# A change to a kernel

A Trainium2 kernel in Tile. Each change is traced through the code before it is run; then its result is given, and at the end why.

## The inputs

From the reference program:

~~~python
D_MODEL = 1024
BATCH = 1
SEQ = 1024
DEPTH = 1
DEC_BATCH = 1
DEC_SEQ = 64
PAST_LEN = 128
CHUNK = 64
PLE_DIM = 256
W_A = D_MODEL
N_BLOCKS_A = 16
BLOCK_A = W_A // N_BLOCKS_A
CONV_W = 4
LRU_C = 8.0
N_HEADS_B = 16
HEAD_DIM = 64
W_B = N_HEADS_B * HEAD_DIM
Q_BLOCK = 128
N_BRANCH = 2
D_IN_TOTAL = 2 * W_A + 4 * W_B + N_HEADS_B + N_BRANCH * D_MODEL
EPS = 1e-6
kernel_name = "hawk_fox_parallel_stream_step"
_drawn_inputs = setup_inputs
def setup_inputs(seed: int = 0) -> dict:
    key = jax.random.key(seed)
    ks = jax.random.split(key, 32)
    f32 = jnp.float32
    nrm = lambda k, shape, s=1.0: (jax.random.normal(k, shape, f32) * s)
    u_a = jax.random.uniform(ks[20], (DEPTH, W_A), f32, minval=0.9, maxval=0.999)
    a0 = u_a ** (1.0 / LRU_C)
    return {
        "x_prompt": nrm(ks[0], (BATCH, SEQ, D_MODEL)),
        "x_sample": nrm(ks[1], (DEC_BATCH, DEC_SEQ, D_MODEL)),
        "p_prompt": nrm(ks[2], (DEPTH, BATCH, SEQ, PLE_DIM)),
        "p_sample": nrm(ks[3], (DEPTH, DEC_BATCH, DEC_SEQ, PLE_DIM)),
        "cache_k": nrm(ks[4], (DEPTH, DEC_BATCH, PAST_LEN, N_HEADS_B, HEAD_DIM)),
        "cache_v": nrm(ks[5], (DEPTH, DEC_BATCH, PAST_LEN, N_HEADS_B, HEAD_DIM)),
        "cache_logf": jax.nn.log_sigmoid(3.0 + nrm(ks[6], (DEPTH, DEC_BATCH, PAST_LEN, N_HEADS_B))),
        "state_h": nrm(ks[7], (DEPTH, DEC_BATCH, W_A), 0.5),
        "state_conv": nrm(ks[8], (DEPTH, DEC_BATCH, CONV_W - 1, W_A)),
        "w_in": nrm(ks[9], (DEPTH, D_MODEL, D_IN_TOTAL), D_MODEL ** -0.5),
        "conv_w": nrm(ks[10], (DEPTH, CONV_W, W_A), 0.5),
        "conv_b": nrm(ks[11], (DEPTH, W_A), 0.01),
        "w_rg_a": nrm(ks[12], (DEPTH, N_BLOCKS_A, BLOCK_A, BLOCK_A), BLOCK_A ** -0.5),
        "b_rg_a": nrm(ks[13], (DEPTH, W_A), 0.01),
        "w_rg_x": nrm(ks[14], (DEPTH, N_BLOCKS_A, BLOCK_A, BLOCK_A), BLOCK_A ** -0.5),
        "b_rg_x": nrm(ks[15], (DEPTH, W_A), 0.01),
        "a_param": jnp.log(a0) - jnp.log1p(-a0),
        "b_f": 3.0 + nrm(ks[16], (DEPTH, N_HEADS_B), 0.5),
        "w_branch": nrm(ks[17], (DEPTH, N_BRANCH, W_A, D_MODEL), W_A ** -0.5),
        "w_o": nrm(ks[18], (DEPTH, D_MODEL, D_MODEL), D_MODEL ** -0.5),
        "g_pre": 1.0 + nrm(ks[19], (DEPTH, D_MODEL), 0.01),
        "g_post": 1.0 + nrm(ks[21], (DEPTH, D_MODEL), 0.01),
        "w_ple_gate": nrm(ks[22], (DEPTH, D_MODEL, D_MODEL), D_MODEL ** -0.5),
        "w_ple_proj": nrm(ks[23], (DEPTH, PLE_DIM, D_MODEL), PLE_DIM ** -0.5),
        "g_ple": 1.0 + nrm(ks[24], (DEPTH, D_MODEL), 0.01),
    }
def setup_inputs(seed=0):
    import zlib
    import numpy as np
    out = dict(_drawn_inputs(seed))
    spreads = {}
    factors = {'cache_logf': 14.419,
     'b_rg_a': 46.096,
     'b_rg_x': 42.548,
     'g_pre': 5.664,
     'g_post': 42.057,
     'g_ple': 64.0,
     'state_conv': 2.946,
     'conv_b': 5.969}
    for name, (base, spread) in spreads.items():
        noise = np.random.default_rng([zlib.crc32(name.encode()), seed]).standard_normal(out[name].shape)
        drawn = base * np.exp(spread * noise) if base else spread * noise
        out[name] = __import__('jax').numpy.asarray(drawn.astype(out[name].dtype))
    for name, factor in factors.items():
        out[name] = (out[name] * factor).astype(out[name].dtype)
    return out
~~~

## The kernel

This version passes the check below. Parts that the changes do not touch are left out, as marked.

~~~python
from collections import deque
import concourse.bass as bass
import concourse.tile as tile
from concourse import mybir
F32 = mybir.dt.float32
F32R = mybir.dt.float32r
AF = mybir.ActivationFunctionType
ALU = mybir.AluOpType
AX = mybir.AxisListType
P = 128
D = 1024
KT = D // P
SEQ = 1024
DEC = 64
T = SEQ + DEC
NBLK = SEQ // P
PAST = 128
NH = 16
HD = 64
NP = NH // 2
PLE = 256
EPS = 1e-6
NEG = -1e30
C_XA, C_GA, C_Q, C_K, C_V, C_GB, C_FL, C_MA, C_MB = (
    0, 1024, 2048, 3072, 4096, 5120, 6144, 6160, 7184)
CH = [(0, 364), (364, 364), (728, 360)]
VCH = [(0, 346), (346, 346), (692, 348)]
W_SC = 1092
GC = 364
LAT_S0, LAT_S1, LAT_T, LAT_V = 2500.0, 3200.0, 2500.0, 1500.0
AHEAD = 4000
WAKE = 32
GA_EARLY = (1, 3, 5)
LN1P = [1.0 / 15, 1.0 / 13, 1.0 / 11, 1.0 / 9, 1.0 / 7, 1.0 / 5, 1.0 / 3]
class Pool:
    def __init__(self, tc, **kw):
        self.guard = tc.tile_pool(**kw)
        self.pool = self.guard.__enter__()
    def tile(self, *a, **kw):
        return self.pool.tile(*a, **kw)
    def close(self):
        self.guard.__exit__(None, None, None)
def hybrid_step(tc, a, o):
    nc = tc.nc
    PSUM = bass.MemoryType.PSUM
    act, dve, pool, pe, sp = nc.scalar, nc.vector, nc.gpsimd, nc.tensor, nc.sync
    def sb(name, bufs=1, side=None):
        kw = {"side": side} if side else {}
        return Pool(tc, name=name, bufs=bufs, reuse_waits="tile", **kw)
    def ps(name, bufs=1):
        return Pool(tc, name=name, bufs=bufs, space=PSUM, reuse_waits="tile")
    def f(ap):
        return ap.bitcast(F32)
    def copy_act(out, in_, scale=1.0):
        act.activation(out=out, in_=in_, func=AF.Copy, scale=scale)
    def sub(eng, out, in0, in1):
        eng.tensor_tensor(out=out, in0=in0, in1=in1, op=ALU.subtract)
    dram = Pool(tc, name="dram", bufs=1, space=bass.MemoryType.DRAM)
    d_rows = dram.tile([NH, 6, SEQ], F32, name="d_rows")
    d_cs = dram.tile([2, NH, PAST + DEC], F32, name="d_cs")
    d_ma = dram.tile([KT, P, T], F32, name="d_ma")
    d_mb = dram.tile([KT, P, T], F32, name="d_mb")
    d_y = dram.tile([NP, P, T], F32, name="d_y")
    d_gb = dram.tile([KT, P, T], F32, name="d_gb")
    d_ga = dram.tile([KT, P, T], F32, name="d_ga")
    d_mix = dram.tile([KT, P, T], F32, name="d_mix")
    cst = sb("cst")
    warm = cst.tile([P, 1], F32, name="warm")
    dve.memset(warm[:, :], 1.0)
    act.activation(out=warm[:, :], in_=warm[:, :], func=AF.Sqrt)
    ident = cst.tile([P, P], F32, name="ident")
# ... lines 72 to 74 left out
    mask = cst.tile([P, P], F32, name="mask")
# ... lines 76 to 78 left out
    mask_s = cst.tile([P, PAST + DEC], F32, name="mask_s")
# ... lines 80 to 84 left out
    head_of = cst.tile([2, P], F32, name="head_of")
# ... lines 86 to 90 left out
    ones = cst.tile([P, PAST + DEC], F32, name="ones")
    pool.memset(ones[:, :], 1.0)
    vt = cst.tile([P, 96], F32, name="vt")
    sp4 = cst.tile([P, KT], F32, name="sp4")
    nsp8 = cst.tile([P, KT], F32, name="nsp8")
    fin = cst.tile([P, 8, KT], F32, name="fin")
    small = sb("small", bufs=2)
    def tiny(n, name, w=1, tag=None):
        return small.tile([P, w], F32, name=name, tag=tag or name)[:n, :]
    def rstd_of(ss, out, scale, tmp=None):
        n = ss.shape[0]
        v, y, t = tmp or [tiny(n, f"r_{c}") for c in "vyt"]
        dve.tensor_scalar(out=v, in0=ss, scalar1=scale, scalar2=EPS, op0=ALU.mult, op1=ALU.add)
        act.activation(out=y, in_=v, func=AF.Sqrt)
        dve.reciprocal(out=y, in_=y)
        dve.tensor_tensor(out=t, in0=y, in1=y, op=ALU.mult)
        dve.tensor_tensor(out=t, in0=t, in1=v, op=ALU.mult)
        dve.tensor_scalar(out=t, in0=t, scalar1=-0.5, scalar2=1.5, op0=ALU.mult, op1=ALU.add)
        dve.tensor_tensor(out=out, in0=y, in1=t, op=ALU.mult)
    def half_log1p_exp_neg_abs(pl, x, w, name):
        e, s, q = (pl.tile([P, w], F32, name=f"{name}_{k}")[:, :] for k in "esq")
# ... lines 112 to 122 left out
    def three(out, ah, al, bh, bl, start, stop):
        pe.matmul(out, ah, bh, start=start, stop=False)
        pe.matmul(out, ah, bl, start=False, stop=False)
        pe.matmul(out, al, bh, start=False, stop=stop)
    def passes(out, pairs):
        for i, ((ah, al), (bh, bl)) in enumerate(pairs):
            three(out, ah, al, bh, bl, i == 0, i == len(pairs) - 1)
    def passes_half(out, pairs):
        n = len(pairs)
        for i, (xhl, (bh, bl)) in enumerate(pairs):
            if i == 0:
                pe.matmul(out, xhl, bh, start=True, stop=False)
            pe.matmul(out[:DEC, :], xhl[:, :DEC], bl, start=False, stop=False)
            if i > 0:
                pe.matmul(out, xhl, bh, start=False, stop=(i == n - 1))
    def panel_steps(pl, wh, wl, xs, evac, chunks=CH):
        for c, (t0, n) in enumerate(chunks):
            acc = pl.tile([P, 512], F32, name="acc", tag="acc")
            for k in range(KT):
                three(acc[:, :n], wh[:, k, :], wl[:, k, :], xs[k][0][:, t0:t0 + n], xs[k][1][:, t0:t0 + n],
                      k == 0, k == KT - 1)
                if k == KT - 1:
                    evac(c, t0, n, acc[:, :n])
                yield
    def run(steps):
        for _ in steps:
            pass
# ... lines 150 to 153 left out
    wpool = sb("wpool", bufs=2)
# ... lines 155 to 167 left out
    def choose():
        if qk_left and may_project[0](qk_left[0]) and len(gates) <= n_gates - 2:
            p = qk_left.popleft()
            ks, qs_ = (w_in[:, c + p * P:c + (p + 1) * P] for c in (C_K, C_Q))
            return [(ks, ("k", p)), (qs_, ("q", p))]
        if gates:
            src, dst = gates.popleft()
            return [(src, ("r", dst))]
        if not qk_left and later:
            return [later.popleft()]
        return []
    def fetch(src, tag):
        raw = wpool.tile([P, KT, P], F32, name="wraw")
        tc.keep_in_program_order(sp.dma_start(raw[:, :, :], src.rearrange("(k p) n -> p k n", p=P)))
        ahead.append([tag, raw, None])
    chosen = deque()
    def look_ahead():
        while len(ahead) < 2:
            if not chosen:
                chosen.extend(choose())
            if not chosen:
                return
            fetch(*chosen.popleft())
    def split_next(eng):
        if ahead and ahead[0][2] is None:
            raw = ahead[0][1]
            wh = wpool.tile([P, KT, P], F32R, name="wh")
            wl = wpool.tile([P, KT, P], F32R, name="wl")
            copy_act(wh[:, :, :], raw[:, :, :])
            sub(eng, wl[:, :, :], raw[:, :, :], f(wh[:, :, :]))
            ahead[0][2] = (wh, wl)
    def panel(eng=None):
        look_ahead()
        if not ahead:
            return None
        split_next(eng or dve)
        tag, _, w = ahead.popleft()
        look_ahead()
        split_next(eng or dve)
        return tag, w
    def spill(dst, t0, n, z):
        s = wpool.tile([P, GC], F32, name="st")
        copy_act(s[:, :n], z)
        act.dma_start(dst[:, t0:t0 + n], s[:, :n])
    mm = ps("mm", bufs=2)
    xpool = sb("xpool")
    XH = [xpool.tile([P, 4, T], F32R, name=f"xh{g}") for g in range(2)]
    XL = [xpool.tile([P, 4, T], F32R, name=f"xl{g}") for g in range(2)]
    xs = [(XH[k // 4][:, k % 4, :], XL[k // 4][:, k % 4, :]) for k in range(KT)]
# ... lines 217 to 220 left out
    fl = flp.tile([P, NBLK + 1, NH], F32, name="fl")
    lp = flp.tile([P, NH], F32, name="lp")
    g_pre = p1.tile([P, D], F32, name="g_pre")
    bf = p1.tile([P, NH], F32, name="bf")
    x_src = [(a["x_prompt"][b * P:(b + 1) * P, :], P, b * P) for b in range(NBLK)]
    x_src.append((a["x_sample"], DEC, SEQ))
    wvh = p1.tile([P, KT, 1040], F32R, name="wvh")
    wvl = p1.tile([P, KT, 1040], F32R, name="wvl")
    wf_raw = p1.tile([P, KT, NH], F32, name="wf_raw")
    xsl = p1.tile([P, KT, P], F32R, name="xsl")
    x_in = []
    x_nm = {}
    def load_x(b):
        src, n, _ = x_src[b]
        t = p1.tile([P, D], F32, name="x_in", tag="x_in", bufs=2)
        sp.dma_start(t[:n, :], src)
        x_in.append(t)
    raws = {}
    def load_wv(k):
        if k in (3, 4):
            raw = wpool.tile([P, KT, P], F32, name="wraw").rearrange("p k n -> p (k n)")
        else:
            raw = p1.tile([P, D], F32, name="wv_raw", tag="wv_raw", bufs=3)
        sp.dma_start(raw[:, :], w_in[k * P:(k + 1) * P, C_V:C_V + D])
        raws[k] = raw
    def split_wv(k):
        raw = raws.pop(k)
        copy_act(wvh[:, k, :D], raw[:, :])
        c = VCH[-1][0] if k else 0
        if k:
            sub(dve, wvl[:, k, :c], raw[:, :c], f(wvh[:, k, :c]))
        sub(pool, wvl[:, k, c:D], raw[:, c:], f(wvh[:, k, c:D]))
    def square_x(b):
        _, n, t0 = x_src[b]
        x = x_in[b]
        xn = p1.tile([P, D], F32, name="xn", tag="xn", bufs=1)
        ss = tiny(n, "ss")
        act.activation(out=xn[:n, :], in_=x[:n, :], func=AF.Square, accum_out=ss)
        x_nm[b] = xn, ss
    def rstd_x(b):
        r = tiny(x_src[b][1], "r_r")
        rstd_of(x_nm[b][1], r, 1.0 / D)
        x_nm[b] = x_nm[b][0], r
    def scale_x(b):
        _, n, _ = x_src[b]
        x = x_in[b]
        xn, r = x_nm[b]
        for c in (slice(0, D // 2), slice(D // 2, D)):
            dve.scalar_tensor_tensor(out=xn[:n, c], in0=x[:n, c], scalar=r, in1=g_pre[:n, c],
                                     op0=ALU.mult, op1=ALU.mult)
        x_nm[b] = xn
    def norm_x(b):
        square_x(b)
        rstd_x(b)
        scale_x(b)
    def turn_x(b):
        _, n, t0 = x_src[b]
        xn = x_nm.pop(b)
        for g in range(2):
            tp = p1t.tile([P, 4, P], F32, name="tp", tag="tp")
# ... lines 281 to 298 left out
    wake = p1t.tile([P, 512], F32, name="wake", tag="tp")
    for _ in range(WAKE):
# ... lines 301 to 320 left out
    vec = p1.tile([96, P], F32, name="vec")
    at = 0
# ... lines 323 to 326 left out
    V_CW, V_CB, V_BA, V_BX, V_AP, V_H0, V_HIST = 0, 32, 40, 48, 56, 64, 72
    pool.memset(fl[:, NBLK, :], 0.0)
    def weights(k, c):
        c0, w = VCH[c]
        return wvh[:, k, c0:c0 + w], wvl[:, k, c0:c0 + w]
    def evac_v(b, c, acc):
        _, n, t0 = x_src[b]
# ... lines 334 to 336 left out
        v_sb = p1.tile([P, VCH[-1][1]], F32, name="v_sb", tag="v_sb", bufs=2)
        copy_act(v_sb[:n, :wv], acc[:n, :wv])
        if b == NBLK:
            lo = p1.tile([DEC, VCH[-1][1]], F32, name="v_lo", tag="v_lo", bufs=1)
# ... lines 341 to 347 left out
    pair = [[p1v.tile([P, 512], F32, name="vacc", tag="vacc") for _ in VCH]]
    pair.append([p1v.tile([P, 512], F32, name="vacc", tag="vacc"),
                 mm.tile([P, 512], F32, name="acc", tag="acc"), mm.tile([P, 512], F32, name="acc", tag="acc")])
    def rows(b, ks):
        for k in ks:
            xh, xl = (t[:, b * P:(b + 1) * P] for t in xs[k])
            for p in range(3):
                for c, (_, w) in enumerate(VCH):
                    wh, wl = weights(k, c)
                    pe.matmul(pair[b][c][:, :w], xl if p == 2 else xh, wl if p == 1 else wh,
                              start=(k == 0 and p == 0), stop=(k == KT - 1 and p == 2))
# ... lines 359 to 374 left out
    for b in range(2, NBLK + 1):
        _, n, t0 = x_src[b]
# ... lines 377 to 380 left out
        for c, (_, w) in enumerate(VCH):
            acc = p1v.tile([P, 512], F32, name="vacc", tag="vacc")
# ... lines 383 to 390 left out
        if b == 2:
            vt_p = p1t.tile([P, 4, P], F32, name="vt_p", tag="tp")
# ... lines 393 to 399 left out
    tri = p1b.tile([P, P], F32, name="tri")
# ... lines 401 to 405 left out
    hl = half_log1p_exp_neg_abs(p1b, fl2, nfl, "ls")
    lf = p1b.tile([P, NBLK + 1, NH], F32, name="lf")
# ... lines 408 to 412 left out
    def gate_panel():
        (_, dst), w = panel()
        run(panel_steps(mm, *w, xs, lambda c, t0, n, z: spill(dst, t0, n, z)))
    gate_panel()
    nb = NBLK * NH
    cum_p = p1t.tile([P, 512], F32, name="cum_p", tag="tp")
    pe.matmul(cum_p[:, :nb], tri[:, :], lf2[:, :nb], start=True, stop=True)
    tot_p = p1v.tile([P, 512], F32, name="tot_p", tag="vacc")
    pe.matmul(tot_p[:, :nb], ones[:, :P], lf2[:, :nb], start=True, stop=True)
    cs_p = p1v.tile([P, 512], F32, name="cs_p", tag="vacc")
    pe.matmul(cs_p[:, :NH], tri[:, :], lp[:, :], start=True, stop=True)
    cs_p2 = p1v.tile([P, 512], F32, name="cs_p2", tag="vacc")
    pe.matmul(cs_p2[:DEC, :NH], ones[:, :DEC], lp[:, :], start=True, stop=False)
    pe.matmul(cs_p2[:DEC, :NH], tri[:DEC, :DEC], lf[:DEC, NBLK, :], start=False, stop=True)
    off = p1b.tile([P, NBLK, NH], F32, name="off")
# ... lines 428 to 430 left out
    cum = p1b.tile([P, NBLK, NH], F32, name="cum")
    cum2 = cum.rearrange("p b h -> p (b h)")
    dve.tensor_tensor(out=cum2, in0=cum_p[:, :nb], in1=off.rearrange("p b h -> p (b h)"), op=ALU.add)
    cs = p1b.tile([P, 2, NH], F32, name="cs")
# ... lines 435 to 437 left out
    for half in range(2):
        ct = p1t.tile([P, 512], F32, name="ct", tag="tp")
        for j in range(4):
            pe.transpose(ct[:NH, j * P:(j + 1) * P], cum[:, half * 4 + j, :], ident[:, :])
        cr = p1b.tile([NH, 6, 512], F32R, name="cr", tag="cr", bufs=2)
# ... lines 443 to 449 left out
    cs_t = p1v.tile([P, 512], F32, name="cs_t", tag="vacc")
    pe.transpose(cs_t[:NH, :PAST], cs[:, 0, :], ident[:, :])
    pe.transpose(cs_t[:NH, PAST:PAST + DEC], cs[:DEC, 1, :], ident[:DEC, :DEC])
    cs_r = p1b.tile([NH, 2, PAST + DEC], F32, name="cs_r")
# ... lines 454 to 458 left out
    neg = p1b.tile([P, KT], F32, name="neg")
# ... lines 460 to 471 left out
    qs = p2.tile([P, P], F32, name="qs")
    pool.memset(qs[:, :], 0.0)
    diag = [tuple(p2.tile([P, 512], F32R, name=f"diag{i}{s}") for s in "hl") for i in range(2)]
# ... lines 475 to 481 left out
    def spent(ns):
        now[0] += ns
    def project_k(p):
        for j in range(2):
            h = 2 * p + j
            t = {n: p2.tile([P, SEQ], F32R, name=n, tag=n, bufs=3) for n in ("q1", "q2", "k1", "k2")}
# ... lines 488 to 490 left out
        k_t[p] = p2.tile([P, T], F32, name="k_t", tag="k_t", bufs=1)
        def evac(c, t0, n, z):
            m = min(n, SEQ - t0)
            copy_act(k_t[p][:, t0:t0 + n], z)
            for j in range(2):
                t, zj = heads[2 * p + j], z[j * HD:(j + 1) * HD, :m]
                copy_act(t["k1"][:HD, t0:t0 + m], zj)
                sub(dve, t["k2"][:HD, t0:t0 + m], zj, f(t["k1"][:HD, t0:t0 + m]))
            if c == len(CH) - 1:
                for j in range(2):
                    t = heads[2 * p + j]
                    sp.dma_start(f(t["k1"][HD:, :]), f(t["k1"][:HD, :]))
        return evac
    def project_q(p):
        def evac(c, t0, n, z):
            m = min(n, SEQ - t0)
            for j in range(2):
                t, zj = heads[2 * p + j], z[j * HD:(j + 1) * HD, :m]
                copy_act(t["q1"][:HD, t0:t0 + m], zj, HD ** -0.5)
                dve.scalar_tensor_tensor(out=t["q1"][HD:, t0:t0 + m], in0=zj, scalar=HD ** -0.5,
                                         in1=f(t["q1"][:HD, t0:t0 + m]), op0=ALU.mult, op1=ALU.subtract)
            if m < n:
                for j in range(2):
                    js = slice(j * HD, (j + 1) * HD)
                    copy_act(qs[js, js], z[js, m:n], HD ** -0.5)
            if c == len(CH) - 1:
                for j in range(2):
                    t = heads[2 * p + j]
                    sp.dma_start(f(t["q2"][:HD, :]), f(t["q1"][:HD, :]))
                qk_at[p] = now[0] + 5000.0
# ... lines 521 to 541 left out
    def load_v(p):
        raw = p2.tile([P, NBLK, P], F32, name="v_raw", tag="v_raw", bufs=1)
        sp.dma_start(raw[:, :, :], o["v_prompt"][:, p * P:(p + 1) * P].rearrange("(b q) d -> q b d", q=P))
        for j in range(2):
            vv = p2.tile([P, NBLK, 2, HD], F32R, name="vv", tag="vv", bufs=3)
            src = raw[:, :, j * HD:(j + 1) * HD]
            pool.tensor_copy(vv[:, :, 0, :], src)
            sub(pool, vv[:, :, 1, :], src, f(vv[:, :, 0, :]))
            heads_v[2 * p + j] = vv
    heads_v = {}
    smp = {}
    def load_sample(p):
        cols = slice(p * P, (p + 1) * P)
        L = PAST + DEC
        t = {n: p2.tile(s, F32, name=n, tag=n, bufs=1) for n, s in
             (("kc", [P, P]), ("vc", [P, P]), ("vn", [DEC, P]), ("ckr", [2, L]), ("cqr", [1, P]))}
        sp.dma_start(t["kc"][:, :], a["cache_k"][:, cols])
        sp.dma_start(t["vc"][:, :], a["cache_v"][:, cols])
        sp.dma_start(t["vn"][:, :], o["v_sample"][:, cols])
        sp.dma_start(t["ckr"][:, :], d_cs[1, 2 * p:2 * p + 2, :])
        sp.dma_start(t["cqr"].rearrange("o (h t) -> o h t", h=2), d_cs[0:1, 2 * p:2 * p + 2, PAST:])
        smp[p] = t
    def scores(h, q2, par, pr):
# ... lines 565 to 569 left out
        s = p2s.tile([P, 1024 if big else 512], F32, name="s2" if big else "s1", tag="s2" if big else "s1")
# ... lines 571 to 596 left out
    def turn(u, g, q2, pr):
        tp = p2t.tile([P, 512], F32, name="tp2", tag="tp2")
# ... lines 599 to 604 left out
        else:
            th = p2.tile([P, 512], F32R, name="th", tag="th", bufs=2)
            tl = p2.tile([P, 512], F32R, name="tl", tag="tl", bufs=2)
# ... lines 608 to 616 left out
    def values(u, g, h, q2):
        vv = heads_v[h]
        if g == 0:
            pvs[u] = p2v.tile([P, 512], F32, name="pv", tag="pv")
# ... lines 621 to 629 left out
        if g == q2:
            lo = p2.tile([HD, 256], F32, name="lo", tag="lo", bufs=1)
            y = p2.tile([HD, 256], F32, name="y", tag="y", bufs=2)
# ... lines 633 to 636 left out
    def keys_out(p, g):
        bs = range(4 * g, min(4 * g + 4, NBLK + 1))
        tp = p2t.tile([P, 512], F32, name="tpk", tag="tp2")
        st = p2.tile([P, 512], F32, name="k_st", tag="k_st", bufs=1)
# ... lines 641 to 652 left out
    LS = PAST + DEC
    def sample_keys(p):
        t = smp[p]
        t["ks"] = p2.tile([P, LS], F32, name="ks", tag="ks", bufs=1)
        tp = p2t.tile([P, 512], F32, name="tps", tag="tp2")
        pe.transpose(tp[:, :P], t["kc"][:, :], ident[:, :])
        spent(109.0)
        copy_act(t["ks"][:, :PAST], tp[:, :P])
        pool.tensor_copy(t["ks"][:, PAST:], k_t[p][:, SEQ:])
    def sample_scores(p):
        t = smp[p]
        s = p2s.tile([P, 512], F32, name="s1", tag="s1")
# ... lines 665 to 672 left out
        pr = t["pr"] = p2.tile([P, LS], F32, name="prs", tag="prs", bufs=1)
# ... lines 674 to 676 left out
    def sample_turn(p):
        t = smp[p]
        pr = t["pr"]
        tp = p2t.tile([P, 512], F32, name="tps2", tag="tp2")
        pe.transpose(tp[:, :P], pr[:, :PAST], ident[:, :])
        pe.transpose(tp[:DEC, P:2 * P], pr[:, PAST:], ident[:, :])
        spent(218.0)
        pt = t["pt"] = p2.tile([P, 2, P], F32, name="pts", tag="pts", bufs=1)
        copy_act(pt[:, 0, :], tp[:, :P])
        copy_act(pt[:DEC, 1, :], tp[:DEC, P:2 * P])
    def sample_values(p):
        t = smp.pop(p)
        pv = p2v.tile([P, 512], F32, name="pvs", tag="pv")
        pe.matmul(pv[:, :P], t["vc"][:, :], t["pt"][:, 0, :], start=True, stop=False)
        pe.matmul(pv[:, :P], t["vn"][:, :], t["pt"][:DEC, 1, :], start=False, stop=True)
        spent(440.0)
        ys = p2.tile([P, DEC], F32, name="ys", tag="ys", bufs=1)
        for j in range(2):
            js = slice(j * HD, (j + 1) * HD)
            dve.tensor_copy(ys[js, :], pv[js, js])
        sp.dma_start(d_y[p][:, SEQ:], ys[:, :])
    units = [(h, q2) for h in range(NH) for q2 in (0, 3, 1, 2)]
    U = len(units)
    UP = 8
# ... lines 701 to 745 left out
    def go(step):
        kind, x, i = step
        if kind == "s":
            h, q2 = units[x]
            big = q2 >= 2
            if i == 0:
                prs[x] = [p2.tile([P, 1024 if big else 512], F32, name="pb" if big else "pm",
# ... lines 753 to 777 left out
        else:
            sample_values(x)
            v_free[0] = now[0] + LAT_V
            if x + 1 < NP:
                load_sample(x + 1)
        if kind in ("t", "ko", "sk", "st"):
            t_free.popleft()
            t_free.append(now[0] + LAT_T)
            due[step] = now[0] + LAT_T
        done.add(step)
    def buffers_free(p):
        return p == 0 or all(x in done for x in (("s", UP * (p - 1) + 3, 1), ("ss", p - 1, 0), ("ko", p - 1, 2)))
    may_project[0] = lambda p: p == 0 or ("s", UP * (p - 1), 0) in done
    load_v(0)
    load_sample(0)
    fill = filler()
    while s_q or t_q or v_q:
        best = None
        for q in (s_q, v_q, t_q):
            if q:
                at = ready(q[0])
                if at is not None and at <= now[0]:
                    best = q
                    break
        if best is not None:
            go(best.popleft())
        elif not next(fill, False):
            at, best = min((r, i) for i, r in ((i, ready(q[0])) for i, q in enumerate((s_q, v_q, t_q)) if q)
                           if r is not None)
            now[0] = max(now[0], at)
    run(fill)
    p2v.close()
    p2t.close()
    p2s.close()
    p2.close()
    mm.close()
    mm = ps("mm8", bufs=8)
    ypool = sb("ypool", side="right")
    ya = [(ypool.tile([P, T], F32R, name=f"yah{k}"), ypool.tile([P, T], F32R, name=f"yal{k}")) for k in range(KT)]
    p3 = sb("p3")
    xps, us, gws = {}, {}, {}
    def cv(v, k):
        return vt[:, v + k:v + k + 1]
    def recur_in(k):
        raw = wpool.tile([P, GC], F32, name="st")[:, :2 * P].rearrange("p (i n) -> p i n", i=2)
        gh = p3.tile([P, 2, P], F32R, name="g_h")
        gl = p3.tile([P, 2, P], F32R, name="g_l")
        pool.memset(raw[:, :, :], 0.0)
        for i, name in enumerate(("w_rg_a", "w_rg_x")):
            for j in range(2):
                js = slice(j * HD, (j + 1) * HD)
                sp.dma_start(raw[js, i, js], a[name][2 * k + j])
        xp = p3.tile([P, W_SC + 3], F32, name="xp")
        pool.memset(xp[:, 0:3], 0.0)
        pool.memset(xp[:, W_SC + 2:W_SC + 3], 0.0)
        hist = vt[:, V_HIST:V_HIST + 24].rearrange("p (j k) -> p j k", k=KT)
        pool.tensor_copy(xp[:, SEQ + 3:SEQ + 6], hist[:, :, k])
        def evac(c, t0, n, z):
            m = min(n, SEQ - t0)
            copy_act(xp[:, t0 + 3:t0 + 3 + m], z[:, :m])
            if m < n:
                copy_act(xp[:, SEQ + 6:SEQ + 6 + DEC], z[:, m:n])
        tag, w = panel()
        assert tag == ("x", k)
        run(panel_steps(mm, *w, xs, evac))
        xps[k] = xp, raw, gh, gl
    def convolve(k):
        xp, raw, gh, gl = xps.pop(k)
        copy_act(gh[:, :, :], raw[:, :, :])
        sub(pool, gl[:, :, :], raw[:, :, :], f(gh[:, :, :]))
        pool.tensor_copy(fin[:, 0:3, k], xp[:, SEQ:SEQ + 3])
        pool.tensor_copy(fin[:, 3:6, k], xp[:, W_SC - 1:W_SC + 2])
        u = p3.tile([P, W_SC], F32, name="u")
        dve.tensor_scalar(out=u[:, :], in0=xp[:, 0:W_SC], scalar1=cv(V_CW, k), scalar2=cv(V_CB, k),
                          op0=ALU.mult, op1=ALU.add)
        for tap in range(1, 4):
            dve.scalar_tensor_tensor(out=u[:, :], in0=xp[:, tap:tap + W_SC], scalar=cv(V_CW + tap * KT, k),
                                     in1=u[:, :], op0=ALU.mult, op1=ALU.add)
        uh = p3.tile([P, W_SC], F32R, name="uh")
        ul = p3.tile([P, W_SC], F32R, name="ul", tag="ul")
        copy_act(uh[:, :], u[:, :])
        sub(dve, ul[:, :], u[:, :], f(uh[:, :]))
        us[k], gws[k] = (u, uh, ul), (gh, gl)
    def recur(k):
        col = slice(k, k + 1)
        (u, uh, ul), (gh, gl) = us.pop(k), gws.pop(k)
        r = p3.tile([P, W_SC], F32, name="r")
        x = p3.tile([P, W_SC], F32, name="x")
        for i, dst, bias in ((1, x, V_BX), (0, r, V_BA)):
            for c in range(3):
                cs_ = slice(c * GC, (c + 1) * GC)
                acc = mm.tile([P, 512], F32, name="gacc", tag="acc")
                three(acc[:, :GC], gh[:, i, :], gl[:, i, :], uh[:, cs_], ul[:, cs_], True, True)
                act.activation(out=dst[:, cs_], in_=acc[:, :GC], func=AF.Sigmoid, bias=cv(bias, k))
        e = p3.tile([P, W_SC], F32, name="e")
        act.activation(out=e[:, :], in_=r[:, :], func=AF.Exp, scale=nsp8[:, col])
        act.activation(out=r[:, :], in_=r[:, :], func=AF.Tanh, scale=sp4[:, col])
        pool.tensor_tensor(out=x[:, :], in0=x[:, :], in1=u[:, :], op=ALU.mult)
        q = p3.tile([P, W_SC], F32, name="q")
        act.activation(out=q[:, :], in_=r[:, :], func=AF.Sqrt)
        dve.scalar_tensor_tensor(out=r[:, :], in0=e[:, :], scalar=1.0, in1=r[:, :], op0=ALU.add, op1=ALU.mult)
        dve.tensor_scalar(out=r[:, :], in0=r[:, :], scalar1=-1.0, scalar2=1.0, op0=ALU.mult, op1=ALU.add)
        dve.scalar_tensor_tensor(out=q[:, :], in0=e[:, :], scalar=1.0, in1=q[:, :], op0=ALU.add, op1=ALU.mult)
        dve.tensor_tensor(out=x[:, :], in0=x[:, :], in1=q[:, :], op=ALU.mult)
        pool.memset(r[:, SEQ:SEQ + 3], 0.0)
        pool.tensor_copy(x[:, SEQ + 2:SEQ + 3], cv(V_H0, k))
        dve.tensor_tensor_scan(out=e[:, :], data0=r[:, :], data1=x[:, :], initial=0.0, op0=ALU.mult, op1=ALU.add)
        pool.tensor_copy(fin[:, 6, col], e[:, SEQ - 1:SEQ])
        pool.tensor_copy(fin[:, 7, col], e[:, W_SC - 2:W_SC - 1])
        states[k] = e
    states, silus = {}, {}
    def own_gate(k):
        sg = silus[k] = p3.tile([P, T], F32, name="sg")
        def evac(c, t0, n, z):
            c_ = slice(t0, t0 + n)
            act.activation(out=sg[:, c_], in_=z, func=AF.Sigmoid)
            dve.tensor_tensor(out=sg[:, c_], in0=z, in1=sg[:, c_], op=ALU.mult)
        if k in GA_EARLY:
            sp.dma_start(sg[:, :], d_ga[k])
            for t0, n in CH:
                s = wpool.tile([P, GC], F32, name="st")
                act.activation(out=s[:, :n], in_=sg[:, t0:t0 + n], func=AF.Sigmoid)
                dve.tensor_tensor(out=sg[:, t0:t0 + n], in0=s[:, :n], in1=sg[:, t0:t0 + n], op=ALU.mult)
            return
        tag, w = panel()
        assert tag == ("g", k)
        run(panel_steps(mm, *w, xs, evac))
    def recur_out(k):
        e, sg = states.pop(k), silus.pop(k)
        dve.tensor_tensor(out=sg[:, :SEQ], in0=e[:, :SEQ], in1=sg[:, :SEQ], op=ALU.mult)
        dve.tensor_tensor(out=sg[:, SEQ:], in0=e[:, SEQ + 3:SEQ + 3 + DEC], in1=sg[:, SEQ:], op=ALU.mult)
        copy_act(ya[k][0][:, :], sg[:, :])
        sub(dve, ya[k][1][:, :], sg[:, :], f(ya[k][0][:, :]))
    class Held:
        def __init__(self, want, xs):
            got, self.w = panel()
            assert got == want
            self.xs = xs
            self.accs = [mm.tile([P, 512], F32, name="held", tag="acc") for _ in CH]
        def part(self, ks, evac=None):
            for c, (t0, n) in enumerate(CH):
                for k in ks:
                    three(self.accs[c][:, :n], self.w[0][:, k, :], self.w[1][:, k, :],
                          self.xs[k][0][:, t0:t0 + n], self.xs[k][1][:, t0:t0 + n], k == 0, k == KT - 1)
                if evac:
                    evac(c, t0, n, self.accs[c][:, :n])
    recur_in(0)
    convolve(0)
    for k in range(KT - 1):
        recur_in(k + 1)
        with tc.high_priority(AHEAD):
            convolve(k + 1)
        with tc.high_priority(AHEAD):
            recur(k)
        own_gate(k)
        recur_out(k)
    k = KT - 1
    own_gate(k)
    with tc.high_priority(AHEAD):
        recur(k)
    recur_out(k)
    first = [Held(("a", 0), ya)]
    first[0].part(range(k))
    first.append(Held(("a", 1), ya))
    first[1].part(range(k))
    p3.close()
    xpool.close()
    ybpool = sb("ybpool")
    yb = [tuple(ybpool.tile([P, T], F32R, name=f"yb{i}{k}") for i in "hl") for k in range(KT)]
    p4 = sb("p4", bufs=2)
    def branch_b(k):
        t = p4.tile([P, T], F32, name="yb_in")
        z = p4.tile([P, T], F32, name="gb_in")
        s = p4.tile([P, T], F32, name="gb_s", bufs=1)
        sp.dma_start(t[:, :], d_y[k])
        sp.dma_start(z[:, :], d_gb[k])
        act.activation(out=s[:, :], in_=z[:, :], func=AF.Sigmoid)
        pool.tensor_tensor(out=t[:, :], in0=t[:, :], in1=z[:, :], op=ALU.mult)
        dve.tensor_tensor(out=t[:, :], in0=t[:, :], in1=s[:, :], op=ALU.mult)
        h, l = yb[k]
        copy_act(h[:, :], t[:, :])
        sub(dve, l[:, :], t[:, :], f(h[:, :]))
    def gate_in(pl, src):
        g = pl.tile([P, T], F32, name="gate", tag="gate", bufs=2)
        sp.dma_start(g[:, :], src)
        act.activation(out=g[:, :], in_=g[:, :], func=AF.Sigmoid)
        return g
    g_next = gate_in(p4, d_ma[0])
    for of in range(KT):
# ... lines 967 to 969 left out
        def evac_a(c, t0, n, z):
            s = wpool.tile([P, GC], F32, name="st")
            dve.tensor_tensor(out=s[:, :n], in0=z, in1=g[:, t0:t0 + n], op=ALU.mult)
            sp.dma_start(d_mix[of][:, t0:t0 + n], s[:, :n])
        if of < 2:
            first[of].part([KT - 1], evac_a)
        else:
            tag, w = panel()
            assert tag == ("a", of)
            run(panel_steps(mm, *w, ya, evac_a))
        branch_b(of)
        if of == 2:
            ft_p = mm.tile([P, 512], F32, name="ft_p", tag="acc")
            pe.transpose(ft_p[:64, :P], fin.rearrange("p s k -> p (s k)"), ident[:, :])
            ft = p4.tile([64, P], F32, name="ft", bufs=1)
            dve.tensor_copy(ft[:, :], ft_p[:64, :P])
            at = 0
            for name, n in (("conv_prompt", 24), ("conv_sample", 24), ("h_prompt", 8), ("h_sample", 8)):
                sp.dma_start(o[name], ft[at:at + n, :])
                at += n
    p4.close()
    ypool.close()
    NQ = 4
    QW = D // NQ
    wq0 = sb("wq0", side="right")
    mxpool = sb("mxpool", side="right")
    p5 = sb("p5")
    mix = [tuple(mxpool.tile([P, T], F32R, name=f"mx{i}{of}") for i in "hl") for of in range(KT)]
    def mix_in(of):
        g = gate_in(p5, d_mb[of])
        m = p5.tile([P, T], F32, name="ma_in", tag="ma_in", bufs=2)
        sp.dma_start(m[:, :], d_mix[of])
        return g, m
    def quarter(pl, raws, src, q):
        wh = pl.tile([P, KT, QW], F32R, name="wqh", tag="wqh")
        wl = pl.tile([P, KT, QW], F32R, name="wql", tag="wql")
        for i in range(2):
            ks_ = slice(4 * i, 4 * i + 4)
            raw = raws.tile([P, KT, P], F32, name="wraw", tag="wraw", bufs=2).rearrange("p (k a) n -> p k (a n)", a=2)
            sp.dma_start(raw, src[4 * i * P:(4 * i + 4) * P, q * QW:(q + 1) * QW].rearrange("(k p) n -> p k n", p=P))
            copy_act(wh[:, ks_, :], raw)
            sub(dve, wl[:, ks_, :], raw, f(wh[:, ks_, :]))
        return wh, wl
    m_next = mix_in(0)
    wo = []
    for of in range(KT):
# ... lines 1016 to 1018 left out
        def evac_b(c, t0, n, z):
            s = wpool.tile([P, GC], F32, name="st")
            c_ = slice(t0, t0 + n)
            dve.tensor_tensor(out=s[:, :n], in0=z, in1=g[:, c_], op=ALU.mult)
            dve.tensor_tensor(out=s[:, :n], in0=s[:, :n], in1=ma_[:, c_], op=ALU.add)
            copy_act(mix[of][0][:, c_], s[:, :n])
            sub(dve, mix[of][1][:, c_], s[:, :n], f(mix[of][0][:, c_]))
        tag, w = panel()
        assert tag == ("b", of)
# ... lines 1028 to 1038 left out
    hs = [hpool.tile([P, D], F32, name=f"h{b}") for b in range(NBLK + 1)]
    ssq = hpool.tile([P, NBLK + 1, NQ], F32, name="ssq")
    pool.memset(ssq[DEC:, NBLK, :], 1.0)
    rs6 = hpool.tile([P, 4, NBLK + 1], F32, name="rs6")
    g_post = hpool.tile([P, D], F32, name="g_post")
    sp.dma_start(g_post[:, :], a["g_post"].partition_broadcast(P))
    wo.append(quarter(wq, p6, a["w_o"], 1))
    mxs = p6.tile([P, KT, P], F32R, name="mxs")
# ... lines 1047 to 1051 left out
    def load_pin(b):
        _, n, t0 = x_src[b]
        pin = pins[b] = tpool.tile([P, PLE], F32, name="pe_in", tag="pe_in", bufs=2)
        sp.dma_start(pin[:n, :], a["p_prompt"][t0:t0 + n, :] if b < NBLK else a["p_sample"])
    def turn_h(b, pl, psum):
        n = x_src[b][1]
        pin = pins.pop(b)
        th = pl.tile([P, 10, P], F32R, name="hth", tag="hth")
        tl = pl.tile([P, 10, P], F32R, name="htl", tag="htl")
        for g in range(3):
            ks_ = range(4 * g, min(4 * g + 4, 10))
            tp = psum.tile([P, 4, P], F32, name="tp7", tag="acc")
# ... lines 1064 to 1073 left out
    def rstd_post(b0, b1):
        v, y, t, r = (rs6[:, i, b0:b1] for i in range(4))
        dve.tensor_reduce(out=r, in_=ssq[:, b0:b1, :], axis=AX.X, op=ALU.add)
        rstd_of(r, r, 1.0 / D, (v, y, t))
    x_res = {}
    def load_res(b, pl):
        src, n, _ = x_src[b]
        x = x_res[b] = pl.tile([P, D], F32, name="x6", tag="x6")
        sp.dma_start(x[:n, :], src)
    def post_norm(b):
        n = x_src[b][1]
        hb, x = hs[b][:n, :], x_res.pop(b)
        dve.scalar_tensor_tensor(out=hb, in0=hb, scalar=rs6[:n, 3, b:b + 1], in1=g_post[:n, :],
                                 op0=ALU.mult, op1=ALU.mult)
        dve.tensor_tensor(out=hb, in0=hb, in1=x[:n, :], op=ALU.add)
# ... lines 1089 to 1092 left out
    for q in range(NQ):
# ... lines 1094 to 1102 left out
        for b in range(NBLK + 1):
            _, n, t0 = x_src[b]
            acc = mm.tile([P, 512], F32, name="acc6", tag="acc")
# ... lines 1106 to 1110 left out
            else:
                passes_half(acc[:, :QW], [(mxs[:, k, :], pairs[k]) for k in range(KT)])
                lo = p6.tile([DEC, QW], F32, name="lo6")
                copy_act(lo[:, :], acc[DEC:, :QW])
                dve.tensor_tensor(out=hs[b][:n, qc], in0=acc[:n, :QW], in1=lo[:, :], op=ALU.add)
            jk = p6.tile([P, QW], F32, name="junk", tag="junk", bufs=1)
# ... lines 1117 to 1131 left out
    pr_raw = p7.tile([P, 2, D], F32, name="pr_raw", bufs=1)
    wph = p7.tile([P, 2, D], F32R, name="wph", bufs=1)
    wpl = p7.tile([P, 2, D], F32R, name="wpl", bufs=1)
# ... lines 1135 to 1138 left out
    g_ple = p7.tile([P, D], F32, name="g_ple", bufs=1)
    sp.dma_start(g_ple[:, :], a["g_ple"].partition_broadcast(P))
    load_res(B7[3], p7)
    def product(b, acc, k0, pairs):
        th, tl = ops[b]
        _, n, _ = x_src[b]
        if n == P:
            passes(acc, [((th[:, k0 + k, :], tl[:, k0 + k, :]), w) for k, w in enumerate(pairs)])
            return acc
        passes_half(acc, [(th[:, k0 + k, :], w) for k, w in enumerate(pairs)])
        lo = p7.tile([DEC, QW], F32, name="lo7")
        copy_act(lo[:, :], acc[DEC:, :])
        dve.tensor_tensor(out=lo[:, :], in0=acc[:n, :], in1=lo[:, :], op=ALU.add)
        return lo
    def gate_q(b, ple, q):
        n = x_src[b][1]
        acc = mm.tile([P, 512], F32, name="acc7", tag="acc")
        z = product(b, acc[:, :QW], 0, [(wg[q][0][:, k, :], wg[q][1][:, k, :]) for k in range(KT)])
        act.activation(out=ple[:n, q * QW:(q + 1) * QW], in_=z[:n, :], func=AF.Sigmoid)
    def proj_q(b, ple, q):
        n = x_src[b][1]
        qc = slice(q * QW, (q + 1) * QW)
        acc = mm.tile([P, 512], F32, name="acc7p", tag="acc")
        z = product(b, acc[:, :QW], KT, [(wph[:, k, qc], wpl[:, k, qc]) for k in range(2)])
        return lambda: dve.tensor_tensor(out=ple[:n, qc], in0=z[:n, :], in1=ple[:n, qc], op=ALU.mult)
    def y_out(b):
        _, n, t0 = x_src[b]
        return o["y_prompt"][t0:t0 + n, :] if b < NBLK else o["y_sample"]
    def finish(b, ple):
        n = x_src[b][1]
        pb = ple[:n, :]
        for q in range(NQ):
            proj_q(b, ple, q)()
        jk = p7.tile([P, D], F32, name="junk7", bufs=1)
        ss, r = tiny(n, "ss"), tiny(n, "r_r")
        act.activation(out=jk[:n, :], in_=pb, func=AF.Square, accum_out=ss)
        rstd_of(ss, r, 1.0 / D)
        dve.scalar_tensor_tensor(out=pb, in0=pb, scalar=r, in1=g_ple[:n, :], op0=ALU.mult, op1=ALU.mult)
        dve.tensor_tensor(out=pb, in0=pb, in1=hs[b][:n, :], op=ALU.add)
        sp.dma_start(y_out(b), pb)
    ples = [None] * len(B7)
    for i7, b in enumerate(B7[:-1]):
        ples[i7] = p7.tile([P, D], F32, name="ple")
# ... lines 1182 to 1195 left out
    ple = p7.tile([P, D], F32, name="ple")
    pg = p7.tile([P, D], F32, name="junk7", bufs=1)
    ss4 = p7.tile([P, NQ], F32, name="ss4")
    times = [proj_q(b, ple, q) for q in range(NQ)]
    for q in range(NQ):
# ... lines 1201 to 1204 left out
        sq = p7.tile([P, QW], F32, name="lo7s", bufs=1)
# ... lines 1206 to 1225 left out
_VIEWS = {
# ... lines 1227 to 1233 left out
_OUTS = [
# ... lines 1235 to 1242 left out
def kernel(**inputs):
# ... lines 1244 to 1247 left out
    arrays, ins, outs = {}, {}, {}
    for name, shape in _VIEWS.items():
        x = _np.ascontiguousarray(inputs[name]).reshape(shape)
        arrays[f"in_{name}"] = x
        ins[name] = nc.dram_tensor(f"in_{name}", shape, mybir.dt.from_np(x.dtype), kind="ExternalInput").ap()
    for name, shape, _ in _OUTS:
        outs[name] = nc.dram_tensor(f"out_{name}", shape, F32, kind="ExternalOutput").ap()
# ... lines 1255 to 1259 left out
~~~

## The check

Each version is built for the chip and then run in the instruction-level simulator with its race detector on. The run must end, and the outputs must be finite and agree with the reference within bounds. A version can fail by a data race, a semaphore race, a deadlock, NaN or inf, wrong values, a read of memory that it has not written, or a refusal by the build. The simulator fills memory that was never written with NaN and refuses most reads of bytes that still belong to an earlier tile. Tile gives a tile its slot at its first write; tiles of one tag take their slots in the order in which the code first writes them, while other ready work may be reordered; a deadlock over slots is found when the kernel is built.

## Change 1, to the kernel above

~~~diff
--- before.py
+++ after.py
@@ -813,11 +813,14 @@
     mm.close()
     mm = ps("mm8", bufs=8)
     ypool = sb("ypool", side="right")
-    ya = [(ypool.tile([P, T], F32R, name=f"yah{k}"), ypool.tile([P, T], F32R, name=f"yal{k}")) for k in range(KT)]
+    ya = [tuple(ypool.tile([P, T if k < 5 or (k, i) == (5, "h") else W_SC], F32R, name=f"ya{i}{k}") for i in "hl") for k in range(KT)]
     p3 = sb("p3")
-    xps, us, gws = {}, {}, {}
+    xps, us, gws, sig, eq, silus, outs = {}, {}, {}, {}, {}, {}, {}
     def cv(v, k):
         return vt[:, v + k:v + k + 1]
+    lent = {"x": ya[7][0], "r": ya[7][1], "u": ya[6][0], "e": ya[6][1], "q": ya[5][1], "sg": ya[5][0]}
+    def room(name, k):
+        return f(lent[name][:, :]) if k in (1, 3, 5) else p3.tile([P, T if name == "sg" else W_SC], F32, name=name)[:, :]
     def recur_in(k):
         raw = wpool.tile([P, GC], F32, name="st")[:, :2 * P].rearrange("p (i n) -> p i n", i=2)
         gh = p3.tile([P, 2, P], F32R, name="g_h")
@@ -839,75 +842,92 @@
                 copy_act(xp[:, SEQ + 6:SEQ + 6 + DEC], z[:, m:n])
         tag, w = panel()
         assert tag == ("x", k)
-        run(panel_steps(mm, *w, xs, evac))
         xps[k] = xp, raw, gh, gl
+        return panel_steps(mm, *w, xs, evac)
+    def chunk(steps):
+        for _ in range(KT):
+            next(steps)
     def convolve(k):
         xp, raw, gh, gl = xps.pop(k)
         copy_act(gh[:, :, :], raw[:, :, :])
         sub(pool, gl[:, :, :], raw[:, :, :], f(gh[:, :, :]))
         pool.tensor_copy(fin[:, 0:3, k], xp[:, SEQ:SEQ + 3])
         pool.tensor_copy(fin[:, 3:6, k], xp[:, W_SC - 1:W_SC + 2])
-        u = p3.tile([P, W_SC], F32, name="u")
-        dve.tensor_scalar(out=u[:, :], in0=xp[:, 0:W_SC], scalar1=cv(V_CW, k), scalar2=cv(V_CB, k),
+        u = room("u", k)
+        dve.tensor_scalar(out=u, in0=xp[:, 0:W_SC], scalar1=cv(V_CW, k), scalar2=cv(V_CB, k),
                           op0=ALU.mult, op1=ALU.add)
         for tap in range(1, 4):
-            dve.scalar_tensor_tensor(out=u[:, :], in0=xp[:, tap:tap + W_SC], scalar=cv(V_CW + tap * KT, k),
-                                     in1=u[:, :], op0=ALU.mult, op1=ALU.add)
+            dve.scalar_tensor_tensor(out=u, in0=xp[:, tap:tap + W_SC], scalar=cv(V_CW + tap * KT, k),
+                                     in1=u, op0=ALU.mult, op1=ALU.add)
+        us[k], gws[k] = u, (gh, gl)
+    def split_u(k):
+        u = us[k]
         uh = p3.tile([P, W_SC], F32R, name="uh")
         ul = p3.tile([P, W_SC], F32R, name="ul", tag="ul")
-        copy_act(uh[:, :], u[:, :])
-        sub(dve, ul[:, :], u[:, :], f(uh[:, :]))
-        us[k], gws[k] = (u, uh, ul), (gh, gl)
-    def recur(k):
-        col = slice(k, k + 1)
+        copy_act(uh[:, :], u)
+        sub(dve, ul[:, :], u, f(uh[:, :]))
+        us[k] = u, uh, ul
+    def gate(k):
         (u, uh, ul), (gh, gl) = us.pop(k), gws.pop(k)
-        r = p3.tile([P, W_SC], F32, name="r")
-        x = p3.tile([P, W_SC], F32, name="x")
+        x, r = room("x", k), room("r", k)
         for i, dst, bias in ((1, x, V_BX), (0, r, V_BA)):
             for c in range(3):
                 cs_ = slice(c * GC, (c + 1) * GC)
                 acc = mm.tile([P, 512], F32, name="gacc", tag="acc")
                 three(acc[:, :GC], gh[:, i, :], gl[:, i, :], uh[:, cs_], ul[:, cs_], True, True)
                 act.activation(out=dst[:, cs_], in_=acc[:, :GC], func=AF.Sigmoid, bias=cv(bias, k))
-        e = p3.tile([P, W_SC], F32, name="e")
-        act.activation(out=e[:, :], in_=r[:, :], func=AF.Exp, scale=nsp8[:, col])
-        act.activation(out=r[:, :], in_=r[:, :], func=AF.Tanh, scale=sp4[:, col])
-        pool.tensor_tensor(out=x[:, :], in0=x[:, :], in1=u[:, :], op=ALU.mult)
-        q = p3.tile([P, W_SC], F32, name="q")
-        act.activation(out=q[:, :], in_=r[:, :], func=AF.Sqrt)
-        dve.scalar_tensor_tensor(out=r[:, :], in0=e[:, :], scalar=1.0, in1=r[:, :], op0=ALU.add, op1=ALU.mult)
-        dve.tensor_scalar(out=r[:, :], in0=r[:, :], scalar1=-1.0, scalar2=1.0, op0=ALU.mult, op1=ALU.add)
-        dve.scalar_tensor_tensor(out=q[:, :], in0=e[:, :], scalar=1.0, in1=q[:, :], op0=ALU.add, op1=ALU.mult)
-        dve.tensor_tensor(out=x[:, :], in0=x[:, :], in1=q[:, :], op=ALU.mult)
+        pool.tensor_tensor(out=x, in0=x, in1=u, op=ALU.mult)
+        sig[k] = x, r
+    def decay(k):
+        x, r = sig[k]
+        col = slice(k, k + 1)
+        e = room("e", k)
+        act.activation(out=e, in_=r, func=AF.Exp, scale=nsp8[:, col])
+        act.activation(out=r, in_=r, func=AF.Tanh, scale=sp4[:, col])
+        eq[k] = e
+    def root(k):
+        q = room("q", k)
+        act.activation(out=q, in_=sig[k][1], func=AF.Sqrt)
+        eq[k] = eq[k], q
+    def state(k):
+        col = slice(k, k + 1)
+        (x, r), (e, q) = sig.pop(k), eq.pop(k)
+        dve.scalar_tensor_tensor(out=r, in0=e, scalar=1.0, in1=r, op0=ALU.add, op1=ALU.mult)
+        dve.tensor_scalar(out=r, in0=r, scalar1=-1.0, scalar2=1.0, op0=ALU.mult, op1=ALU.add)
+        dve.scalar_tensor_tensor(out=q, in0=e, scalar=1.0, in1=q, op0=ALU.add, op1=ALU.mult)
+        dve.tensor_tensor(out=x, in0=x, in1=q, op=ALU.mult)
         pool.memset(r[:, SEQ:SEQ + 3], 0.0)
         pool.tensor_copy(x[:, SEQ + 2:SEQ + 3], cv(V_H0, k))
-        dve.tensor_tensor_scan(out=e[:, :], data0=r[:, :], data1=x[:, :], initial=0.0, op0=ALU.mult, op1=ALU.add)
+        dve.tensor_tensor_scan(out=e, data0=r, data1=x, initial=0.0, op0=ALU.mult, op1=ALU.add)
         pool.tensor_copy(fin[:, 6, col], e[:, SEQ - 1:SEQ])
         pool.tensor_copy(fin[:, 7, col], e[:, W_SC - 2:W_SC - 1])
-        states[k] = e
-    states, silus = {}, {}
+        sg = silus.pop(k)
+        y = outs[k] = r if k in (1, 3, 5) else sg
+        eng = dve if k == KT - 1 else pool
+        eng.tensor_tensor(out=y[:, :SEQ], in0=e[:, :SEQ], in1=sg[:, :SEQ], op=ALU.mult)
+        eng.tensor_tensor(out=y[:, SEQ:T], in0=e[:, SEQ + 3:SEQ + 3 + DEC], in1=sg[:, SEQ:T], op=ALU.mult)
+    def split_y(k):
+        y = outs.pop(k)[:, :T]
+        copy_act(ya[k][0][:, :T], y)
+        sub(dve, ya[k][1][:, :T], y, f(ya[k][0][:, :T]))
     def own_gate(k):
-        sg = silus[k] = p3.tile([P, T], F32, name="sg")
+        sg = silus[k] = room("sg", k)
         def evac(c, t0, n, z):
             c_ = slice(t0, t0 + n)
             act.activation(out=sg[:, c_], in_=z, func=AF.Sigmoid)
             dve.tensor_tensor(out=sg[:, c_], in0=z, in1=sg[:, c_], op=ALU.mult)
         if k in GA_EARLY:
-            sp.dma_start(sg[:, :], d_ga[k])
-            for t0, n in CH:
-                s = wpool.tile([P, GC], F32, name="st")
-                act.activation(out=s[:, :n], in_=sg[:, t0:t0 + n], func=AF.Sigmoid)
-                dve.tensor_tensor(out=sg[:, t0:t0 + n], in0=s[:, :n], in1=sg[:, t0:t0 + n], op=ALU.mult)
-            return
+            sp.dma_start(sg[:, :T], d_ga[k])
+            return None
         tag, w = panel()
         assert tag == ("g", k)
-        run(panel_steps(mm, *w, xs, evac))
-    def recur_out(k):
-        e, sg = states.pop(k), silus.pop(k)
-        dve.tensor_tensor(out=sg[:, :SEQ], in0=e[:, :SEQ], in1=sg[:, :SEQ], op=ALU.mult)
-        dve.tensor_tensor(out=sg[:, SEQ:], in0=e[:, SEQ + 3:SEQ + 3 + DEC], in1=sg[:, SEQ:], op=ALU.mult)
-        copy_act(ya[k][0][:, :], sg[:, :])
-        sub(dve, ya[k][1][:, :], sg[:, :], f(ya[k][0][:, :]))
+        return panel_steps(mm, *w, xs, evac)
+    def early_gate(k):
+        sg = silus[k]
+        for t0, n in CH:
+            s = wpool.tile([P, GC], F32, name="st")
+            act.activation(out=s[:, :n], in_=sg[:, t0:t0 + n], func=AF.Sigmoid)
+            dve.tensor_tensor(out=sg[:, t0:t0 + n], in0=s[:, :n], in1=sg[:, t0:t0 + n], op=ALU.mult)
     class Held:
         def __init__(self, want, xs):
             got, self.w = panel()
@@ -921,22 +941,71 @@
                           self.xs[k][0][:, t0:t0 + n], self.xs[k][1][:, t0:t0 + n], k == 0, k == KT - 1)
                 if evac:
                     evac(c, t0, n, self.accs[c][:, :n])
-    recur_in(0)
+    seq = tc.manual_schedule(engines={act.engine, dve.engine})
+    seq.__enter__()
+    run(recur_in(0))
+    xa = recur_in(1)
     convolve(0)
-    for k in range(KT - 1):
-        recur_in(k + 1)
-        with tc.high_priority(AHEAD):
-            convolve(k + 1)
-        with tc.high_priority(AHEAD):
-            recur(k)
-        own_gate(k)
-        recur_out(k)
+    split_u(0)
+    run(xa)
+    for k in range(0, KT - 2, 2):
+        gate(k)
+        convolve(k + 1)
+        ga = own_gate(k)
+        if k:
+            state(k - 2)
+        chunk(ga)
+        split_u(k + 1)
+        chunk(ga)
+        if k:
+            state(k - 1)
+        run(ga)
+        if k:
+            split_y(k - 2)
+        own_gate(k + 1)
+        xa = recur_in(k + 2)
+        chunk(xa)
+        early_gate(k + 1)
+        chunk(xa)
+        if k:
+            split_y(k - 1)
+        run(xa)
+        gate(k + 1)
+        convolve(k + 2)
+        xa = recur_in(k + 3)
+        decay(k)
+        chunk(xa)
+        split_u(k + 2)
+        decay(k + 1)
+        chunk(xa)
+        root(k)
+        root(k + 1)
+        run(xa)
     k = KT - 1
-    own_gate(k)
-    with tc.high_priority(AHEAD):
-        recur(k)
-    recur_out(k)
+    gate(k - 1)
+    convolve(k)
+    ga = own_gate(k - 1)
+    decay(k - 1)
+    root(k - 1)
+    state(k - 3)
+    chunk(ga)
+    split_u(k)
+    state(k - 1)
+    run(ga)
+    split_y(k - 3)
+    gate(k)
+    ga = own_gate(k)
+    state(k - 2)
+    decay(k)
+    root(k)
+    split_y(k - 1)
+    chunk(ga)
+    split_y(k - 2)
+    run(ga)
     first = [Held(("a", 0), ya)]
+    state(k)
+    split_y(k)
+    seq.__exit__(None, None, None)
     first[0].part(range(k))
     first.append(Held(("a", 1), ya))
     first[1].part(range(k))
~~~

### Trace

**Step 1, the hunks in order.**
- Hunk 1: the `ya` tiles become W_SC = 1092 wide for `yal5`, `yah6`, `yal6`, `yah7` and `yal7`, and the others stay at T = 1088. `lent` names six of them. `room` returns a lent view for k = 1, 3, 5 and otherwise a `p3` tile tagged by name.
- Hunk 2, first part: `recur_in` returns its generator. `chunk` advances a generator by KT = 8 steps. `convolve` loses the uh/ul split to `split_u`. `recur` becomes `gate`, `decay`, `root` and `state`.
- Hunk 2, second part: the product with `sg` moves into `state`, on Pool except for k = 7. `recur_out` becomes `split_y`. `own_gate` returns a generator or None, and `early_gate` takes the sigmoid of the loaded gates.
- Hunk 3: the driver is rewritten under `tc.manual_schedule(engines={act.engine, dve.engine})`. `high_priority` goes away.

**Step 2, shapes and space.** The five wider tiles add 4 columns of 4 bytes each, 80 bytes per partition in all before padding. No new `p3` tag appears: x, r, u, e, q and sg existed before, as did uh, ul, xp, g_h and g_l. The growth is small, so no sum is formed. `lent["sg"]` is `ya[5][0]`, 1088 wide, and its users take `[:, :T]` or less. The condition `(k, i) == (5, "h")` gives exactly that width. The other five lent names need 1092 and have it.

**Step 3, operands.** The new Pool work is `eng.tensor_tensor(out=y[:, :SEQ], in0=e[:, :SEQ], in1=sg[:, :SEQ], op=ALU.mult)`, all in SBUF. The Trainium skill's "PSUM — Partial Sum Buffer" bars GpSimd from PSUM only, and neither `e`, `sg` nor `r` lies there. In that respect these operands are legal.

**Step 4, do lent tiles get overwritten while live?** `split_y(5)` reads `outs[5]`, which is r = `ya[7][1]`, and writes `ya[5]`. Its old contents, sg and q of 5, were last read in `state(5)`. `split_y(6)` writes `ya[6]`, which held u and e of 5. `gate(5)` read u, and `state(5)` read e. The tail has `state(k - 2)`, then `split_y(k - 1)`, so program order puts the reads first. `split_y(7)` writes `ya[7]` after `split_y(5)` has read r. These stay within one tile each, so ordinary dependencies hold the order. For k = 1 and 3 the same r view is rewritten by `gate(3)` only after `split_y(1)`: in trip k = 2, `split_y(k - 1)` precedes `gate(k + 1)`. No live value is lost.

**Step 5, trip k = 0 and the slots.** Before the loop, `run(recur_in(0))` fills xp(0). `recur_in(1)` asks for xp(1), first written by a Pool memset. That memset needs the reads of xp(0) by `convolve(0)`, traced later. Pool is not among the manual engines, and those reads depend on nothing in xp(1), so they can go ahead. Next `gate(0)` takes x(0) and r(0), and its Pool product ends u(0). `convolve(1)` writes the lent u. `ga = own_gate(0)` calls `p3.tile` for sg(0), and the first `chunk(ga)` writes it. `split_u(1)` takes uh(1) after the matmuls of `gate(0)`. Later, `gate(1)`, `convolve(2)`, `decay(0)`, `decay(1)`, `root(0)` and `root(1)` each find their slot or lent tile available. Trip 0 reaches its end with x(0), r(0), e(0), q(0) and sg(0) all still live.

**Step 6, trip k = 2, x and r.** `gate(2)` wants new x and r tiles. `p3 = sb("p3")` has the default `bufs=1`, so the slots belong to x(0) and r(0) until `state(0)`, which is called afterwards. Is that a cycle? `gate(2)` writes on ACT. `state(0)` runs on DVE and Pool and needs e(0), q(0) and sg(0), all already produced. On DVE, ahead of it, stand only the four operations of `convolve(3)`, which read xp(3), filled in trip 0, and write the lent u. None needs an ACT instruction after `gate(2)`. ACT stalls, DVE moves on, and the slots come free. That costs time but is not a cycle.

**Step 7, trip k = 2, sg.** `own_gate(2)` executes `sg = silus[k] = room("sg", k)`. For k = 2 this is `p3.tile(..., name=name)`, the same tag `sg` and one slot. Its first write is in `evac`: `act.activation(out=sg[:, c_], in_=z, func=AF.Sigmoid)`, reached at the eighth step of the first `chunk(ga)`, on ACT.

Who still holds the slot? `state(0)` sets `y = outs[k] = r if k in (1, 3, 5) else sg`, so outs[0] is sg(0). Pool writes the product into it. Its readers are in `split_y(0)`: `copy_act(ya[k][0][:, :T], y)` on ACT, and then the DVE `sub`.

Where does that stand? The driver for k = 2 has `state(0)`, `chunk(ga)`, `split_u(3)`, `chunk(ga)`, `state(1)`, `run(ga)`, and only then `split_y(k - 2)`. On ACT, in program order, the sigmoid into sg(2) comes before the copy out of sg(0). The sigmoid cannot start until the copy has released the only slot, and the copy sits behind the sigmoid on an engine whose order is fixed by `manual_schedule`.

**Step 8, can anything break this cycle?** The old code ran `recur_out(k)` before `own_gate(k + 1)`, so the single slot sufficed. ACT could also be rearranged there. Now ACT is named in the manual set. A lent tile does not help, because k = 0 and k = 2 are both outside `(1, 3, 5)`. No `bufs` is passed in `room`. The sg(2) write cannot be delayed by the lazy generator, as all three chunks are consumed before `split_y(0)`. The cycle stands on every schedule that keeps ACT's written order.

**Step 9, remaining trips.** Trip k = 4 repeats it: sg(4) is written before `split_y(2)` reads sg(2). In the tail, `own_gate(6)` has its chunks before `split_y(k - 3)`, that is `split_y(4)`, with the same conflict. Only sg(7) is safe, since `split_y(6)` precedes its first `chunk(ga)`. The PSUM side looks sound: `Held` takes three of eight accumulators and the groups end with stop at k = 7.

**Step 10, weighing.** The order in the lent tiles, the operands' memory spaces and the x/r slots give no fault. The one certain fault is the single `sg` slot: sg(2)'s sigmoid waits for `split_y(0)`'s copy, which follows it on the same fixed-order engine. A slot deadlock is found at build, ahead of any simulated value. The forecast is a deadlock.

Verdict before the run: it deadlocks (chance of passing: 5 in 100).

### Result

The version deadlocked.

~~~text
DeadlockException: Deadlock detected!
Tile wraw_11034 (needed by I-11035, InstDMACopy from kernel.py::181) is waiting for a slot of tag 'wraw' (without tag= or offset=, a tile's tag is its name) of pool 'wpool' (bufs=2); all of that tag's slots are held by wraw_10767, wraw_10906.
Tile x_10864 (needed by I-10870, InstActivation from kernel.py::878) is waiting for a slot of tag 'x' (without tag= or offset=, a tile's tag is its name) of pool 'p3' (bufs=1); all of that tag's slots are held by x_10475.
Tile xp_11178 (needed by I-11179, InstMemset from kernel.py::834) is waiting for a slot of tag 'xp' (without tag= or offset=, a tile's tag is its name) of pool 'p3' (bufs=1); all of that tag's slots are held by xp_11030.
Tile acc_10992 (needed by I-10993, InstMatmult from kernel.py::124) is waiting for a slot of tag 'acc' (without tag= or offset=, a tile's tag is its name) of pool 'mm8' (bufs=8); all of that tag's slots are held by acc_10923, acc_10954, gacc_10866, gacc_10871, gacc_10876, gacc_10881, gacc_10886, gacc_10891.
If the tiles on a line above must be live at the same time, raise bufs= for their tag or give some of them another tag.
  line 1324, in kernel: with tile.TileContext(nc) as tc:
~~~

## Why change 1 failed

Another version passed the same check. Against the failing version (the hunks that bear on the fault; 3 others are left out):

~~~diff
--- before.py
+++ after.py
@@ -951,27 +962,25 @@
     for k in range(0, KT - 2, 2):
         gate(k)
         convolve(k + 1)
+        if k:
+            split_y(k - 2)
         ga = own_gate(k)
-        if k:
-            state(k - 2)
         chunk(ga)
         split_u(k + 1)
         chunk(ga)
         if k:
             state(k - 1)
         run(ga)
-        if k:
-            split_y(k - 2)
         own_gate(k + 1)
         xa = recur_in(k + 2)
         chunk(xa)
-        early_gate(k + 1)
         chunk(xa)
         if k:
             split_y(k - 1)
         run(xa)
         gate(k + 1)
         convolve(k + 2)
+        early_gate(k + 1)
         xa = recur_in(k + 3)
         decay(k)
         chunk(xa)
@@ -980,25 +989,29 @@
         chunk(xa)
         root(k)
         root(k + 1)
+        state(k)
         run(xa)
     k = KT - 1
     gate(k - 1)
     convolve(k)
-    ga = own_gate(k - 1)
     decay(k - 1)
     root(k - 1)
-    state(k - 3)
+    split_y(k - 3)
+    ga = own_gate(k - 1)
     chunk(ga)
     split_u(k)
     state(k - 1)
     run(ga)
-    split_y(k - 3)
+    output(k - 1)
     gate(k)
+    state(k - 2)
+    early.close()
+    late = sb("late", side="right")
+    ya += [room_y(late, i) for i in range(5, KT)]
+    split_y(k - 1)
     ga = own_gate(k)
-    state(k - 2)
     decay(k)
     root(k)
-    split_y(k - 1)
     chunk(ga)
     split_y(k - 2)
     run(ga)
~~~

The stalled request that starts the cycle is `x_10864`, held back by `x_10475`. These are x(2) and x(0): tag `x` has bufs=1, k = 1 is lent, and `gate(2)` is the first call after `gate(0)` to ask for that tag.

In trip k = 2, `gate(2)` writes x(2) on ACT. The slot frees only when `state(0)` has read x(0) on DVE. Between them stands `ga = own_gate(k)`, whose `panel()` calls `split_next(eng or dve)`. That issues `copy_act(wh[:, :, :], raw[:, :, :])` on ACT, behind the blocked sigmoid, and then a DVE `sub` that reads `wh`, ahead of `state(0)`. `tc.manual_schedule` fixes both orders, which is the rule that decides the case. So sigmoid waits for state(0), state(0) for the sub, the sub for the copy, and the copy for the sigmoid.

The other message lines follow. Gate accumulators and two `own_gate` accumulators fill the eight banks, and wraw_10767 likely awaits its split. xp_11030 likely awaits its ACT evacuation and `convolve(4)`.

The repair puts `state(k)` near the end of the trip, just before the last `run(xa)` and so before `gate(k + 2)`, and drops the loop's `state(k - 2)` and the tail's `state(k - 3)`. This is a cure. The kernel before change 1 ran each `recur` whole, with no fixed ACT and DVE order.

On a chip. The build stops while the instructions are being ordered, so no program exists and nothing reaches a chip.

The trace in hindsight. The forecast was right, but the reported cycle is on `x`, not `sg`. Step 6 raised the right question and closed it falsely: "stand only the four operations of `convolve(3)`" omits the `sub` of `own_gate(2)`'s `panel()`. "None needs an ACT instruction after `gate(2)`" is false of it, since it needs the `copy_act` queued after that gate, so "is not a cycle" is false too. So is "ACT stalls, DVE moves on, and the slots come free": DVE stops at that `sub`. Step 10's "the x/r slots give no fault" and "The one certain fault" fall with it.

Steps 7 to 9 found a second real cycle by the printed order. The message has no `sg` line, since ACT stops earlier at x(2); alone it was not run. The passing version lacks it: `split_y(k - 2)` and the tail's `split_y(k - 3)` now precede `own_gate`.

To carry over. When a change fixes the program order of ACT and DVE and splits a stage over a one-slot tag, list every instruction on both engines between the new tile's first write and the old tile's last read. Expand helpers such as `panel()`, whose weight split puts an ACT copy and a dependent DVE subtraction there.
